# A change to a kernel

A Trainium2 kernel in raw Bass. Each change is traced through the code before it is run; then its result is given, and at the end why.

## The inputs

From the reference program:

~~~python
D_MODEL = 1024
BATCH = 1
SEQ = 256
DEPTH = 1
HG_HEADS = 4
HG_DK = 128
HG_DV = 128
HG_KEY_WIDTH = HG_HEADS * HG_DK
HG_WIDTH = HG_HEADS * HG_DV
HG_CHUNK = 64
MB_HEADS = 8
MB_DH = 64
MB_WIDTH = MB_HEADS * MB_DH
MB_BLOCK = 256
MB_TOPK = 3
MB_QCHUNK = 16
REL_BUCKETS = 32
REL_MAX_DIST = 128
N_GROUPS = 4
EXPERTS_PER_GROUP = 8
N_EXPERTS = N_GROUPS * EXPERTS_PER_GROUP
TOP_K = 2
EXPERT_HIDDEN = 512
MOE_BLOCK = 128
DN_ALPHA = (2.0 * DEPTH) ** 0.25
DN_BETA = (8.0 * DEPTH) ** -0.25
NORM_EPS = 1e-5
IN_SIZES = (HG_KEY_WIDTH, HG_KEY_WIDTH, HG_WIDTH, HG_WIDTH, MB_WIDTH, MB_WIDTH, MB_WIDTH, D_MODEL, D_MODEL)
IN_COLS = sum(IN_SIZES)
DEPTH_2 = 2
FOX_HEADS = 8
FOX_HEAD_DIM = 64
DIFF_HEADS = 4
DIFF_HEAD_DIM = 64
DIFF_V_DIM = 2 * DIFF_HEAD_DIM
FOX_WIDTH = FOX_HEADS * FOX_HEAD_DIM
DIFF_WIDTH = DIFF_HEADS * DIFF_V_DIM
MIX_WIDTH = FOX_WIDTH + DIFF_WIDTH
D_FF = 2816
Q_BLOCK = 128
ROPE_THETA = 10000.0
FFN_RES_WEIGHT = 0.5
IN_COLS_2 = int(sum(IN_SPLITS))
def setup_inputs(seed=0):
    out = dict(first_inputs(seed))
    for name, value in second_inputs(seed + 1).items():
        if name != "x":
            out[name + "_2"] = value
    return out
def setup_inputs(seed=0):
    import zlib
    import numpy as np
    out = dict(_drawn_inputs(seed))
    spreads = {}
    factors = {'lb_logits': 3.875,
     'hg_norm_g': 2.798,
     'rel_bias': 3.114,
     'b_group': 4.058,
     'b_expert': 4.35,
     'ffn1_norm_2': 4.287,
     'lambda_q1_2': 4.528,
     'diff_subln_2': 17.005,
     'ffn2_norm_2': 5.815,
     'final_norm_2': 7.493,
     'mix_norm_2': 2.973,
     'lambda_q2_2': 3.714,
     'lambda_k2_2': 3.305}
    for name, (base, spread) in spreads.items():
        noise = np.random.default_rng([zlib.crc32(name.encode()), seed]).standard_normal(out[name].shape)
        drawn = base * np.exp(spread * noise) if base else spread * noise
        out[name] = __import__('jax').numpy.asarray(drawn.astype(out[name].dtype))
    for name, factor in factors.items():
        out[name] = (out[name] * factor).astype(out[name].dtype)
    return out
~~~

## The kernel

This version passes the check below. Parts that the changes do not touch are left out, as marked.

~~~python
import math
from contextlib import ExitStack
import numpy as np
import concourse.bass as bass
from concourse import mybir
F32 = mybir.dt.float32
F32R = mybir.dt.float32r
I32 = mybir.dt.int32
ALU = mybir.AluOpType
ACT = mybir.ActivationFunctionType
AX = mybir.AxisListType
P = 128
T = 256
TT = T // P
D = 1024
KB = D // P
# ... lines 17 to 19 left out
MB_HEADS = 8
DH = 64
BUCKETS = 32
# ... lines 23 to 28 left out
LAYERS = 2
D_FF = 2816
CHUNKS = D_FF // P
EPS = 1e-5
ALPHA = 2.0 ** 0.25
NEG = -1e30
PER_SLOT = 24
SLOT = PER_SLOT * P
RING = 8
PLACES = (6, 7, 0, 1, 5)
# ... lines 39 to 41 left out
VCOLS = 256
V_SLOTS = 4
T_BLOCKS = 36
FIRST_SLOTS = 16 + 6
EXPERT_SLOTS = 4
MOE_SLOTS = EXPERTS * EXPERT_SLOTS
# ... lines 48 to 53 stand in the diff
MIX_SLOTS = len(MIX_ORDER) + 4
MIX_AT = CHUNKS
FFN2_AT = MIX_AT + MIX_SLOTS
LAYER_SLOTS = FFN2_AT + CHUNKS
# ... lines 58 to 62 left out
FIRST_UNITS = 22
LAYER_UNITS = len(MIX_ORDER)
LOCAL = T
SEEN = (slice(0, P), slice(P, 3 * P))
# ... lines 67 to 73 stand in the diff
ROWS = {"b_router": ROUTED}
def offsets(widths):
    at, out = 0, {}
    for name, width in widths.items():
        out[name] = (at, width)
        at += width
# ... lines 80 to 106 left out
THIRD = SLOT // THIRDS
# ... lines 108 to 126 left out
def program(nc, x_in, first_w, moe_w, layer_w, consts_in, late_in, iota_in, params_in, rows_in, b_v_in, out):
    ctx = ExitStack()
    with ctx:
        def sb(name, shape, dt=F32):
            return ctx.enter_context(nc.sbuf_tensor(name, shape, dt))
# ... lines 132 to 141 left out
        def S(name):
            if name not in sems:
                sems[name] = ctx.enter_context(nc.semaphore(name))
            return sems[name]
        c_at, c_n = offsets(CONSTS)
        late_at, late_n = offsets(LATE)
        p_at, p_n = offsets(PARAMS)
        l_at, l_n = offsets(LAYER_PARAMS)
        r_at, r_n = offsets(ROWS)
        consts = sb("consts", [P, c_n])
        params = sb("params", [P, p_n])
        rows = sb("rows", [1, r_n])
        ring, lo_first, w_hi, lo_last = overlaid("ring", [P, RING, SLOT], 0, {
            "lo_first": (2, SLOT), "w_hi": (HI_BUFS, SLOT), "lo_last": (3, SLOT)}, 0)
        x_t = sb("x_t", [P, KB, T])
        h_t = sb("h_t", [P, KB, T])
        sq = sb("sq", [P, KB, T])
        stat = sb("stat", [P, 4, T])
        vtok = sb("vtok", [P, TT, D])
        probs = sb("probs", [P, 4, TT, T])
        probs_t = sb("probs_t", [P, 2, TT, T])
        small = sb("small", [P, 4, 4, TT])
        meta = sb("meta", [1, 2 * EXPERTS], I32)
        lbs = sb("lbs", [P, 24])
        negb_tile = sb("negb", [P, 12])
        negb = negb_tile[:, 0:4]
        norm_cols = sb("norm_cols", [P, 4 * KB + 2])
        gain_squared, gain_bias, gain_first, bias_squared = (norm_cols[:, KB * i:KB * (i + 1)] for i in range(4))
        bias_sum, bias_mean = norm_cols[:, 4 * KB:4 * KB + 1], norm_cols[:, 4 * KB + 1:4 * KB + 2]
        lams = sb("lams", [P, 8])
# ... lines 172 to 178 stand in the diff
        area, hi_front, _, lo_front, hi_back, lo_back, _, h_hi, h_lo, hid_hi, hid_lo = overlaid(
            "area", [P, AREA], 0,
            {"hi_front": (4, T), "skip_front": (8, T), "lo_front": (4, T), "hi_back": (4, T), "lo_back": (4, T),
             "skip_back": (AREA - SPLIT - 24 * T,),
             "h_hi": (KB, T), "h_lo": (KB, T), "hid_hi": (3, T), "hid_lo": (3, T)}, 0)
# ... lines 184 to 222 left out
        three = carve({"qk": (16, T), "od": (4, T), "ncum": (T,), "ffn": (4, T),
# ... lines 224 to 230 left out
        copies = nc.dram_tensor("bias_copies_dram", [P, MB_HEADS * 2 * T], F32, kind="Internal").ap()
        ps = [ctx.enter_context(nc.psum_tensor(f"bank{i}", [P, 512], F32)) for i in range(8)]
# ... lines 233 to 267 left out
        def late(name):
# ... lines 269 to 289 left out
        GATE_BANKS = ((0, 1, 2, 3), MIXED_BANKS)
        PROJECT_BANKS = (0, 1, 6, 0, 1, 0, 1, 0, 1, 0, 1, 0)
        def is_ffn(q):
            return not MIX_AT <= q % LAYER_SLOTS < FFN2_AT
        def ends_update(q):
            return q % LAYER_SLOTS in (CHUNKS - 1, FFN2_AT - 1, LAYER_SLOTS - 1)
        def update_of(q):
            return 3 + 3 * (q // LAYER_SLOTS) + (CHUNKS - 1, FFN2_AT - 1, LAYER_SLOTS - 1).index(q % LAYER_SLOTS)
        def ffn_slots(q):
            return sum(is_ffn(n) for n in range(q + 1))
        def a_part_used(eng, q):
            if q % LAYER_SLOTS == FFN2_AT - 1:
                eng.wait_ge(S("wide_done"), PAIRS * update_of(q))
            else:
                eng.wait_ge(S("a_used"), sum(n % LAYER_SLOTS != FFN2_AT - 1 for n in range(q + 1)))
        def slot_consumed(eng, q):
# ... lines 306 to 309 left out
            else:
                eng.wait_ge(S("b_used"), sum(is_ffn(n) and not ends_update(n) for n in range(q + 1)))
        def lo_of(q):
            place = PLACES[q % len(PLACES)]
            return lo_first[:, place, :] if place < 2 else lo_last[:, place - 5, :]
# ... lines 315 to 320 stand in the diff
        layer_full = [S(f"layer_full{i}") for i in range(len(PLACES))]
        moe_full = ring_full + [layer_full[i] for i in AREA_FULL]
        third_landed = layer_full[0], layer_full[4], ring_full[RING - 1]
        def moe_slot(m):
            return ring[:, MOE_RING[m], :] if m < RING else area[:, (m - RING) * SLOT:(m - RING + 1) * SLOT]
        def moe_fills(m):
            return 16 * FIRST_FULL[AREA_FULL[m - RING]] if m >= RING else 16 * (m == RING - 1)
        diff_stat = ffs[:, 3, 0, :]
# ... lines 329 to 334 left out
        def _(sp):
            def fill(m, src):
                sp.dma_start(moe_slot(m), src).then_inc(moe_full[m], 16)
            def slot_of(w, at):
                return w[bass.ds(at, 1)].rearrange("a p n -> (a p) n")
            sp.dma_start(x_t[:], x_in).then_inc(S("x_loaded"), 16)
            for n in range(FIRST_SLOTS):
                if n == 0:
                    for i, landed in enumerate(third_landed):
                        cols = slice(THIRD * i, THIRD * (i + 1))
                        sp.dma_start(first_raw(0)[:, cols], first_w[0][:, cols]).then_inc(landed, 16)
                    sp.dma_start(params[:], params_in).then_inc(S("params_loaded"), 16)
# ... lines 347 to 355 left out
            sp.wait_ge(S("hi_a_ready"), first_split(FIRST_SLOTS - 2))
# ... lines 357 to 382 left out
            for q in range(LAYERS * LAYER_SLOTS):
# ... lines 384 to 388 left out
                sp.dma_start(ring[:, PLACES[at], :], layer_w[q]).then_inc(layer_full[at], 16)
                layer, n = divmod(q - len(PLACES), LAYER_SLOTS)
                for i in PARTNERS_AFTER.get(n - MIX_AT, ()):
                    pair = slice(2 * i, 2 * i + 2)
                    sp.wait_ge(S("qk_read"), PAIRED * layer + i + 1)
                    for b in range(P // 32):
                        to, of = slice(32 * b, 32 * b + 32), slice(32 * (b ^ 1), 32 * (b ^ 1) + 32)
                        sp.dma_start(partner[to, pair, :], qk[of, pair, :]).then_inc(partner_landed[i % 2], 16)
# ... lines 397 to 402 left out
        def _(pool):
# ... lines 404 to 413 left out
            src = bass.AP(tensor=copies.tensor, offset=P - 1, ap=[[rows_of - 1, P], [2 * T, MB_HEADS], [1, LOCAL]])
            pool.dma_start(bias, src).then_inc(S("bias_loaded"), 16)
# ... lines 416 to 475 left out
            pool.dma_start(three["late"], late_in).then_inc(S("late_loaded"), 16)
# ... lines 477 to 486 left out
        def _(pe):
            def half(bank, i, parts=P):
                return ps[bank][0:parts, i * T:(i + 1) * T]
# ... lines 490 to 525 left out
            def product(out_ap, a_hi, a_lo, b_hi, b_lo, start, stop, **flags):
                pe.matmul(out_ap, a_hi, b_hi, start=start, stop=False, **flags)
                pe.matmul(out_ap, a_hi, b_lo, start=False, stop=False, **flags)
                return pe.matmul(out_ap, a_lo, b_hi, start=False, stop=stop, **flags)
# ... lines 530 to 592 left out
            def hg_out():
# ... lines 594 to 596 left out
                for h in range(HG_HEADS):
                    bank = 4 + h // 2
# ... lines 599 to 655 left out
            def column_block(u, side, i, out_ap):
                n, at = slot_of_block(i), i % 3 * KB
                if i == 0:
# ... lines 659 to 661 left out
                    pe.wait_ge(S("hi_a_ready"), 1)
                    for k in range(KB):
                        pe.wait_ge(S("h_ready"), k + 1)
                        cols = slice(k * P, (k + 1) * P)
# ... lines 666 to 671 left out
                for k in range(KB):
                    cols = slice((at + k) * P, (at + k + 1) * P)
# ... lines 674 to 684 left out
            def value_block(u, i):
                n, v = V_FIRST + i, V_ORDER[i]
                pe.wait_ge(S("lo_a_ready"), first_split(n))
                for j in range(TT):
                    tokens = slice(j * P, (j + 1) * P)
                    pe.matmul(half(unit_bank(u), j), ones[0:1, :], b_v[:, v * VCOLS:(v + 1) * VCOLS],
                              start=True, stop=False)
                    for k in range(KB):
                        cols = slice(k * VCOLS, (k + 1) * VCOLS)
# ... lines 694 to 769 left out
            pe.matmul(half(0, 0), ones, x_t[:, KB - 1, :], start=False, stop=True).then_inc(S("sum_ready"), 1)
# ... lines 771 to 837 left out
            def expert(turn, held):
# ... lines 839 to 842 left out
                with pe.Fori(0, passes) as w:
# ... lines 844 to 858 left out
                    for k in range(KB):
                        weights = expert_weights(n0, k * D, turn)
                        tokens = picked_t[:, k % 2, k // 2 * WIN:(k // 2 + 1) * WIN]
# ... lines 862 to 880 left out
                    for k in range(4):
                        weights = expert_weights(n0, (KB + k) * D, turn)
                        tokens = two["hid_t"][:, k * WIN:(k + 1) * WIN]
# ... lines 884 to 897 left out
            def norm_sum(value):
                pe.wait_ge(S("sq_summed"), value - 1)
                pe.matmul(half(4, 0), ones, sq[:, 0, :], start=True, stop=True).then_inc(S("sum_ready"), 1)
# ... lines 901 to 905 left out
            def swiglu(layer, f):
# ... lines 907 to 909 left out
                def gate_up(c):
                    q, bank = at + c, GATE_BANKS[f][c % 4]
# ... lines 912 to 922 left out
                    m.then_inc(S("a_used"), 1)
# ... lines 924 to 942 left out
            def mixer(layer):
                at = LAYER_SLOTS * layer + MIX_AT
                value = 3 * layer + 2
                def evacuated(name):
                    if name[0] == "v":
                        pe.wait_ge(S("v_read"), V_SLOTS * layer + VALUES_AT.index(name) + 1)
                    else:
                        pe.wait_ge(S("qk_read"), PAIRED * layer + HEADS_AT.index(name) + 1)
                def project(u):
                    q, bank = at + u, PROJECT_BANKS[u]
                    pe.wait_ge(S("lo_a_ready"), FIRST_SPLIT + q + 1)
                    if bank in PROJECT_BANKS[:u]:
                        evacuated(MIX_ORDER[max(n for n in range(u) if PROJECT_BANKS[n] == bank)])
                    order = [(part, k) for part in range(2) for k in range(KB)]
                    for part, k in sorted(order, key=lambda n: n[1]) if u == 0 else order:
                        if u == 0 and part == 0:
                            block_ready(value, k)
                        if u == 1 and part == 1 and k == 0:
# ... lines 961 to 982 stand in the diff
                        m = pe.matmul(ps[5][:, j:j + 1], stat[0:1, 3, j * P:(j + 1) * P], ones[0:1, 0:1],
                                      start=True, stop=True)
                    m.then_inc(S("r_turned"), 1)
                def lam_sum():
                    pe.wait_ge(S("lam_ready"), layer + 1)
                    pe.wait_ge(S("r_tok_ready"), layer + 1)
                    pe.matmul(ps[5][:, 256:258], ones[0:DH, :], lams[0:DH, 0:2], start=True, stop=True)\
                        .then_inc(S("lam_done"), 1)
                def cumulated():
# ... lines 992 to 994 left out
                    for copy in range(2):
                        to = slice(DH * copy, DH * copy + 8)
                        pe.matmul(ps[5][to, 0:P], ffs[:, 5, 0, :], tri, start=True, stop=True)
                        pe.matmul(ps[5][to, P:T], ffs[:, 5, 0, :], ones, start=True, stop=False)
# ... lines 999 to 1007 stand in the diff
                    else:
                        evacuated(f"f{n - 4}")
                    if n == 4:
                        pe.wait_ge(S("ncum_ready"), layer + 1)
                    for j in range(TT):
                        for unit in range(2):
                            rows_of = slice(DH * unit, DH * (unit + 1))
                            m = pe.matmul(ps[2 + unit][:, SEEN[j]], qk[rows_of, 2 * n, j * P:(j + 1) * P],
                                          qk[rows_of, 2 * n + 1, 0:(j + 1) * P], start=True, stop=n < 4)
                        if n >= 4:
                            for unit in range(2):
                                few, h = slice(DH * unit, DH * unit + 8), 2 * (n - 4) + unit
# ... lines 1020 to 1034 left out
                def values(n):
# ... lines 1036 to 1039 left out
                    for i in range(TT):
# ... lines 1041 to 1045 left out
                        else:
                            for unit in range(2):
                                cols = (2 * (n - 4) + unit) * DH
# ... lines 1049 to 1068 left out
                def out_part(k):
# ... lines 1070 to 1084 left out
                    if side and k < KB - 1:
                        m.then_inc(S("a_used"), 1)
# ... lines 1087 to 1136 left out
            for p in range(PAIRS):
                pe.wait_ge(S("sq_ready"), PAIRS * (1 + 3 * LAYERS) + p + 1)
# ... lines 1139 to 1145 left out
        def _(act):
# ... lines 1147 to 1150 left out
            def squares(waited, value):
                for p in range(PAIRS):
# ... lines 1153 to 1155 left out
                    act.activation(sq[:, pair, :], x_t[:, pair, :], ACT.Square).then_inc(S("sq_ready"), 1)
# ... lines 1157 to 1171 left out
            def split_hi(n):
# ... lines 1173 to 1175 left out
                if n < 2:
                    for i in range(THIRDS):
                        if n == 0:
                            act.wait_ge(third_landed[i], 16)
                        cols = slice(THIRD * i, THIRD * (i + 1))
                        act.copy(first_hi(n)[:, cols], first_raw(n)[:, cols]).then_inc(S("hi_a_ready"), 1)
                    return
                cols = slice(0, first_width(n))
                act.copy(first_hi(n)[:, cols], first_raw(n)[:, cols]).then_inc(S("hi_a_ready"), 1)
            act.wait_ge(S("x_loaded"), 16)
            for k in range(KB):
                act.copy(wide_hi(k), x_t[:, k, :]).then_inc(S("h_hi_ready"), 1)
# ... lines 1188 to 1191 left out
            def copy_band():
                act.wait_ge(S("band_done"), SUB)
                act.copy(band_rows, ps[4][:, 0:T]).then_inc(S("band_rows_ready"), 1)
            def copy_levels():
                act.wait_ge(S("level_done"), 4)
                act.wait_ge(S("intra_ready"), 1)
                for m in range(3):
                    n = SUB << m
                    src = ps[(2, 3, 6)[m]][:, :].rearrange("p (h j c l) -> p h j c l", h=4, j=TT, l=n)
# ... lines 1201 to 1211 left out
            def evacuate(u):
# ... lines 1213 to 1217 left out
                else:
                    act.wait_ge(S("proj_done"), 1 + sum((w + 1) % 3 != 2 for kind, w in units[:u] if kind == "t"))
                bank = unit_bank(u)
# ... lines 1221 to 1223 left out
                for side in range(2 if what == "t" else 0):
                    b = BLOCK_ORDER[i + side]
                    src, by = ps[bank][:, side * T:(side + 1) * T], param("b_in", b)
# ... lines 1227 to 1233 left out
                    elif b < 16:
                        m = act.activation(mq[:, b - 12, :], src, ACT.Identity, bias=lbs[:, 8 + b:9 + b],
                                           scale=DH ** -0.5)
# ... lines 1237 to 1243 left out
            def attended_hi(n):
                act.wait_ge(S("score_done"), PAIRS)
                act.wait_ge(S("o_copied"), n + 1)
                act.copy(ab_hi(4 + n), attended[:, n, :]).then_inc(S("h_hi_ready"), 1)
            def hg_hi(i):
                act.wait_ge(S("hg_normed"), i + 1)
                pair = slice(2 * i, 2 * i + 2)
                act.copy(hi_front[:, pair, :], h_t[:, pair, :]).then_inc(S("h_hi_ready"), 1)
            def mixed_wide_hi(j):
                act.wait_ge(S("mixed_ready"), j + 1)
                act.copy(wide_hi(j), sq[:, j, :]).then_inc(S("h_hi_ready"), 1)
# ... lines 1255 to 1324 left out
            for k in range(4):
                act.activation(h_t[:, k, :], x_t[:, k, :], ACT.Copy, scale=param("ln1_g", k)).then_inc(S("router_in"), 1)
# ... lines 1327 to 1334 left out
            act.copy(stat[:, 1, :], ps[1][:, T:2 * T]).then_inc(S("router_in"), 1)
            act.wait_ge(S("x_tok_done"), 1)
            for j in range(TT):
                for i in range(2):
                    m = act.activation(vtok[:, j, i * 512:(i + 1) * 512], ps[4 + 2 * j + i][:, :], ACT.Copy,
                                       scale=r_tok[:, j:j + 1])
# ... lines 1341 to 1345 left out
            with act.Fori(0, EXPERTS) as e:
# ... lines 1347 to 1349 left out
                with act.Fori(0, passes) as w:
                    act.wait_ge(S("picked_done"), before + w + 1)
                    settled(act)
                    act.copy(picked, ps[2][:, 0:T].rearrange("p (s n) -> p s n", s=2)).then_inc(S("picked_ready"), 1)
# ... lines 1354 to 1358 left out
                    act.copy(share_t, ps[2][:, T:2 * T]).then_inc(S("share_t_ready"), 1)
                    act.wait_ge(S("down_done"), before + w + 1)
                    settled(act)
                    act.copy(y, ps[3][:, 0:T].rearrange("p (s n) -> p s n", s=2)).then_inc(S("y_ready"), 1)
            act.copy(lbs[:, 0:1], lbs[:, 4:5]).then_inc(S("moe_done"), 1)
            def hi_a(q):
                if q >= LAYERS * LAYER_SLOTS:
                    return
# ... lines 1367 to 1373 stand in the diff
                act.copy(hi_of(q)[:, part_b], ring[:, PLACES[q % len(PLACES)], part_b]).then_inc(S("hi_b_ready"), 1)
            def square(p):
                pair = slice(2 * p, 2 * p + 2)
                act.activation(sq[:, pair, :], x_t[:, pair, :], ACT.Square).then_inc(S("sq_ready"), 1)
            def tokens_hi(value, q_before):
                for p in range(PAIRS):
                    act.wait_ge(S("x_updates"), PAIRS * (1 + value) + p + 1)
                    if p == 0 and q_before % LAYER_SLOTS != FFN2_AT - 1:
# ... lines 1382 to 1384 left out
                    for k in (2 * p, 2 * p + 1):
                        act.activation(h_hi[:, k, :], x_t[:, k, :], ACT.Copy, scale=norm_gain(value, k))\
# ... lines 1387 to 1393 left out
            def swiglu(layer, f):
                at = LAYER_SLOTS * layer + FFN2_AT * f
# ... lines 1396 to 1403 left out
                else:
                    act.wait_ge(S("var_ready"), 4)
                    act.activation(stat[:, 0, :], stat[:, 1, :], ACT.Sqrt, bias=bias_mean, scale=1.0 / D)\
# ... lines 1407 to 1419 left out
            def second_norm_made(p):
                act.wait_ge(S("scaled"), 4 + KB + p + 1)
                for k in (2 * p, 2 * p + 1):
                    m = act.activation(x_t[:, k, :], x_t[:, k, :], ACT.Identity, scale=param("ln2_g", k),
                                       bias=param("ln2_b", k))
                m.then_inc(S("x_updates"), 1)
            def mixer(layer):
                at = LAYER_SLOTS * layer + MIX_AT
                value = 3 * layer + 2
                def evacuate(u):
                    slot_at = sum(is_ffn(n) or n % LAYER_SLOTS != FFN2_AT - 1 for n in range(at + u + 1))
# ... lines 1431 to 1438 stand in the diff
                    for unit in range(2 * (n % 2), 2 * (n % 2) + 2):
                        for j in range(TT):
                            p = seen[:, unit, SEEN[j]]
# ... lines 1442 to 1444 left out
                def copy_turned(n):
# ... lines 1446 to 1448 left out
                    m = act.copy(pair_t[n % 2][:, 0, 0:3 * P], ps[4][:, 0:3 * P])
                    if n >= 4:
                        m = act.copy(pair_t[n % 2][:, 1, 0:3 * P], ps[5][:, 0:3 * P])
# ... lines 1452 to 1456 left out
                def mixed_hi(lo, hi):
                    act.copy(h_hi[:, lo:hi, :], h_t[:, lo:hi, :]).then_inc(S("mix_hi_ready"), 1)
                tokens_hi(value, at - 1)
                table_for_root()
                hi_a(at + 2)
# ... lines 1462 to 1471 stand in the diff
                act.activation(lams[:, 2:4], ps[5][:, 256:258], ACT.Exp).then_inc(S("lam_exp"), 1)
                hi_a(at + 6)
                exponents(0)
# ... lines 1475 to 1531 left out
            for p in range(PAIRS):
                act.wait_ge(S("x_updates"), PAIRS * (2 + 3 * LAYERS) + p + 1)
# ... lines 1534 to 1536 left out
        def _(dve):
            own = Chain(dve, S("dve_own"))
            tt, ts, stt = dve.tensor_tensor, dve.tensor_scalar, dve.scalar_tensor_tensor
            def over(a, n, where=1):
                v = a.unsqueeze(where)
                return v.to_broadcast([*v.shape[:where], n, *v.shape[where + 1:]])
# ... lines 1543 to 1566 left out
            def split_lo(n):
                if n < 2:
                    for i in range(THIRDS):
                        dve.wait_ge(S("hi_a_ready"), first_split(n, i))
                        cols = slice(THIRD * i, THIRD * (i + 1))
# ... lines 1572 to 1574 left out
                dve.wait_ge(S("hi_a_ready"), first_split(n))
                cols = slice(0, first_width(n))
# ... lines 1577 to 1609 left out
            def tokens_lo(value, k):
                dve.wait_ge(S("h_hi_ready"), FIRST_H + KB * (value - 1) + k + 1)
                if value == 1:
                    stt(h_lo[:, k, :], h_t[:, k, :], first_bias[:, k:k + 1], h_hi[:, k, :].bitcast(F32),
                        ALU.add, ALU.subtract).then_inc(S("h_ready"), 1)
# ... lines 1615 to 1627 stand in the diff
                tt(lo_of(q)[:, part_b], ring[:, PLACES[q % len(PLACES)], part_b], hi_of(q)[:, part_b].bitcast(F32),
                   ALU.subtract).then_inc(S("lo_b_ready"), 1)
            def factor_of_tokens(bank, sums, n):
                dve.wait_ge(S("sum_ready"), sums)
                ts(r_tok[:], ps[bank][:, 0:TT], 1.0 / D, EPS, ALU.mult, ALU.add).then_inc(S("var_ready"), 1)
                dve.wait_ge(S("std_ready"), n + 1)
                dve.reciprocal(r_tok[:], r_tok[:]).then_inc(S("factor_ready"), 1)
                dve.wait_ge(S("factor_spread"), min(n, 3) + 1)
            def half_of(bank):
                return ps[bank][:, 0:T]
            def second_norm():
                dve.wait_ge(S("x_updates"), 2 * PAIRS)
                own(tt(h_t[:, 2:4, :], x_t[:, 4:6, :], x_t[:, 6:8, :], ALU.add))
                dve.wait_ge(S("x_by_pool"), 3)
                tt(h_t[:, 0:2, :], h_t[:, 0:2, :], h_t[:, 2:4, :], ALU.add).then_inc(S("folded"), 1)
                lo_a(0, slice(0, D))
                dve.wait_ge(S("sum_ready"), 3)
                for p in range(PAIRS):
                    pair = x_t[:, 2 * p:2 * p + 2, :]
                    stt(pair, over(ps[0][:, 0:T], 2), -1.0 / D, pair, ALU.mult, ALU.add).then_inc(S("centred"), 1)
# ... lines 1648 to 1651 left out
                lo_a(0, slice(D, PART_A * P))
                dve.wait_ge(S("sum_ready"), 4)
                ts(r_tok[:], ps[1][:, 0:TT], 1.0 / D, EPS, ALU.mult, ALU.add).then_inc(S("var_ready"), 1)
                dve.wait_ge(S("std_ready"), 3)
                dve.reciprocal(r_tok[:], r_tok[:]).then_inc(S("factor_ready"), 1)
# ... lines 1657 to 1676 left out
            def residual_scaled(p):
                pair = x_t[:, 2 * p:2 * p + 2, :]
                tt(pair, pair, over(stat[:, 2, :], 2), ALU.mult).then_inc(S("scaled"), 1)
            dve.wait_ge(S("x_loaded"), 16)
            for k in range(KB):
                dve.wait_ge(S("h_hi_ready"), k + 1)
                tt(wide_lo(k), x_t[:, k, :], wide_hi(k).bitcast(F32), ALU.subtract).then_inc(S("h_ready"), 1)
# ... lines 1684 to 1788 left out
            def mix(j):
# ... lines 1790 to 1883 left out
            for p in range(PAIRS):
                pair = x_t[:, 2 * p:2 * p + 2, :]
                stt(pair, over(ps[0][:, 0:T], 2), -1.0 / D, pair, ALU.mult, ALU.add).then_inc(S("centred"), 1)
# ... lines 1887 to 1893 left out
            for k in range(4, KB):
                ts(h_t[:, k, :], x_t[:, k, :], param("ln1_g", k), None, ALU.mult).then_inc(S("scaled"), 1)
            dve.wait_ge(S("sum_ready"), 2)
            ts(r_tok[:], ps[1][:, 0:TT], 1.0 / D, EPS, ALU.mult, ALU.add).then_inc(S("var_ready"), 1)
            dve.wait_ge(S("std_ready"), 2)
            dve.reciprocal(r_tok[:], r_tok[:]).then_inc(S("factor_ready"), 1)
# ... lines 1900 to 1907 left out
            top1, top2, den, w1, w2 = (routing[:, a:a + TT] for a in (616, 618, 620, 622, 624))
# ... lines 1909 to 1923 left out
            tt(shifted, lg, over(gmax, GROUPS, 2), ALU.subtract).then_inc(S("group_shifted"), 1)
# ... lines 1925 to 1966 left out
            with dve.Fori(0, EXPERTS) as e:
# ... lines 1968 to 1970 left out
                with dve.Fori(0, passes_r) as w:
                    first = nc.s_assert_within(w * P, 0, (WINDOWS - 1) * P,
                                               skip_runtime_bounds_check_because="an expert has at most T tokens")
# ... lines 1974 to 1984 left out
                    by_block = params[:, p_at["ln1_b"][0]:p_at["ln1_b"][0] + KB].rearrange("p (g s) -> p s g", s=2)
                    tt(picked_t.rearrange("p s (g n) -> p s g n", n=WIN),
                       ps[1][:, P:3 * P].rearrange("p (s g n) -> p s g n", s=2, n=WIN), over(by_block, WIN, 3), ALU.add)\
# ... lines 1988 to 1991 left out
                    dve.wait_ge(S("hid_turned"), before + w + 1)
                    settled(dve)
                    dve.tensor_copy(two["hid_t"], ps[1][:, 0:P]).then_inc(S("hid_t_ready"), 1)
            dve.wait_ge(S("x_by_pool"), 2)
# ... lines 1996 to 2005 stand in the diff
                m.then_inc(S("lam_ready"), 1)
                tt(lams[:, 5:6], gain(layer, "subln", 0), lam_init(layer, 1), ALU.mult)
            def swiglu(layer, f):
                at = LAYER_SLOTS * layer + FFN2_AT * f
                value = 3 * layer + 1 + 2 * f
                if at:
                    squares_summed(value)
                    lo_a(at + 2)
# ... lines 2014 to 2016 left out
                for c in range(CHUNKS):
                    n, bank = CHUNKS * (2 * layer + f) + c, GATE_BANKS[f][c % 4]
                    dve.wait_ge(S("a_used"), sum(i % LAYER_SLOTS != FFN2_AT - 1 for i in range(at + c + 1)))
                    sg, hid = gated[:, n % 2, :], hidden[:, n % 2, :]
                    tt(sg, ps[bank][:, 0:T], stat[:, 3, :], ALU.mult).then_inc(S("gate_scaled"), 1)
# ... lines 2022 to 2025 left out
                    own(tt(hid, sg, ps[bank][:, T:2 * T], ALU.mult))
# ... lines 2027 to 2029 left out
                    if c:
                        lo_a(at + c + 2)
# ... lines 2032 to 2035 left out
            def mixer(layer):
                at = LAYER_SLOTS * layer + MIX_AT
                value = 3 * layer + 2
                def evacuate(u):
                    dve.wait_ge(S("a_used"), sum(n % LAYER_SLOTS != FFN2_AT - 1 for n in range(at + u + 1)))
# ... lines 2041 to 2085 left out
                def diff_norm(i):
                    dve.wait_ge(S("od_factors"), 2 * layer + i + 1)
                    pair = slice(2 * i, 2 * i + 2)
                    stt(h_t[:, pair, :], od[:, pair, :], lams[:, 5:6], halves(7), ALU.mult, ALU.mult)\
                        .then_inc(S("diff_made"), 1)
                def mixed_lo(n, lo, hi):
                    dve.wait_ge(S("mix_hi_ready"), 5 * layer + n)
                    tt(h_lo[:, lo:hi, :], h_t[:, lo:hi, :], h_hi[:, lo:hi, :].bitcast(F32), ALU.subtract)\
                        .then_inc(S("mix_in_ready"), 1)
                squares_summed(value)
                lo_a(at + 2)
# ... lines 2097 to 2099 left out
                lo_a(at + 3)
                evacuate(0)
                evacuate(1)
                lo_a(at + 4)
# ... lines 2104 to 2113 stand in the diff
                stt(ffs[:, 1, :, :], z, -1.0, z, ALU.mult, ALU.min).then_inc(S("forget_shifted"), 1)
                rope(0)
                lo_a(at + 5)
                evacuate(3)
# ... lines 2118 to 2120 left out
                stt(ffs[:, 5, :, :], z, 0.0, ffs[:, 4, :, :], ALU.min, ALU.subtract).then_inc(S("log_f_ready"), 1)
                dve.wait_ge(S("lam_exp"), layer + 1)
                own(stt(lams[:, 4:5], lams[:, 3:4], lam_init(layer, 0), lams[:, 2:3], ALU.subtract, ALU.subtract))
                reciprocals(0)
                lo_a(at + 6)
# ... lines 2126 to 2129 left out
                lo_a(at + 7)
# ... lines 2131 to 2134 left out
                for copy in range(2):
                    to = slice(DH * copy, DH * copy + 8)
                    m = ts(ncum[to, :], ps[5][to, 0:T], -1.0, None, ALU.mult)
# ... lines 2138 to 2194 left out
def constant_tables():
# ... lines 2196 to 2198 left out
    half = BUCKETS // 2
# ... lines 2200 to 2220 left out
    causal = np.concatenate([np.where(t[None, :(j + 1) * P] <= (idx + j * P)[:, None], 0.0, NEG)
                             for j in range(TT)], 1)
    late = {"cos": np.tile(np.cos(angle).T, (2, 1)), "sin": sign[:, None] * np.tile(np.sin(angle).T, (2, 1)),
# ... lines 2224 to 2231 left out
def flat(*parts):
    return np.concatenate([p.reshape(P, -1) for p in parts], axis=1)
def slots(a, n):
    full = np.zeros((P, n * SLOT), np.float32)
    full[:, :a.shape[1]] = a
    return full.reshape(P, n, SLOT).transpose(1, 0, 2)
def token_major(w):
    out = []
    for v in range(w.shape[1] // VCOLS):
        part = w[:, v * VCOLS:(v + 1) * VCOLS].reshape(KB, P, VCOLS).transpose(1, 0, 2)
# ... lines 2242 to 2245 left out
FORGET = slice(3 * MB_HEADS * DH, 3 * MB_HEADS * DH + 8)
def layouts(i):
    w, b = i["w_in"][0], i["b_in"][0]
    at = {}
# ... lines 2250 to 2252 left out
        at[name] = slice(first, first + n)
        first += n
    early, later = ("q", "f", "g"), ("mq", "mk", "ga", "gb")
    blocks = slots(flat(*[sub_blocks(w[:, at[n]]) for n in ("q", "f", "mq", "mk", "g", "ga", "gb")]), T_BLOCKS // 3)
    value_slots = token_major(np.concatenate([w[:, at["v"]], w[:, at["mv"]]], axis=1))
    ab = np.concatenate([sub_blocks(i["w_proj_a"][0]), sub_blocks(i["w_proj_b"][0])], axis=2)
    router = np.concatenate([i["w_group"][0], i["w_expert"][0]], axis=1).reshape(KB, P, ROUTED).transpose(1, 0, 2)
    first_w = np.concatenate([
        blocks[:V_FIRST], value_slots[list(V_ORDER)], blocks[V_FIRST:],
        slots(flat(ab, sub_blocks(i["w_out"][0]), router), 6)])
    moe_w = np.empty((MOE_SLOTS, P, SLOT), np.float32)
    for e in range(EXPERTS):
        up = i["w_gate_up"][0, e].reshape(KB, P, 2, GROUP, P).transpose(1, 0, 3, 2, 4)
        down = i["w_down"][0, e].reshape(4, P, D).transpose(1, 0, 2)
        moe_w[4 * e:4 * e + 4] = slots(flat(up, down), 4)
    layer_w = np.empty((LAYERS * LAYER_SLOTS, P, SLOT), np.float32)
    for n in range(LAYERS):
        at_n = n * LAYER_SLOTS
        for first, name in ((0, "ffn1"), (FFN2_AT, "ffn2")):
            gu, down = i[f"{name}_w_gate_up_2"][n], i[f"{name}_w_down_2"][n]
            gate, up = sub_blocks(gu[:, :D_FF]), sub_blocks(gu[:, D_FF:])
            for c in range(CHUNKS):
                layer_w[at_n + first + c] = flat(gate[:, c], up[:, c], down[c * P:(c + 1) * P])
        w2 = i["w_in_2"][n]
        fq, fk, fv, _, dq, dk, dv = np.split(w2, np.cumsum([512, 512, 512, 8, 512, 512]), axis=1)
        v = token_major(np.concatenate([fv, dv], axis=1))
        heads = {"d": (sub_blocks(dq), sub_blocks(dk)), "f": (sub_blocks(fq), sub_blocks(fk))}
        w_out = i["w_out_2"][n].reshape(KB, P, D)
# ... lines 2281 to 2286 stand in the diff
    b_in = np.concatenate([columns(b[at[n]]) for n in early + later], axis=1)
    rel = np.zeros((P, MB_HEADS), np.float32)
    rel[:BUCKETS] = i["rel_bias"]
    per_layer = []
    for n in range(LAYERS):
# ... lines 2292 to 2296 left out
    params = np.concatenate([
        b_in, columns(i["lb_logits"][0]), columns(i["lb_logits"][1]), columns(i["hg_norm_g"][0]),
        columns(i["ln1_g"][0]), columns(i["ln1_b"][0]), columns(i["ln2_g"][0]), columns(i["ln2_b"][0]),
        rel, columns(i["final_norm_2"]), *per_layer], axis=1)
    rows = np.concatenate([i["b_group"][0], i["b_expert"][0]])[None]
# ... lines 2302 to 2310 stand in the diff
    import concourse.bacc as bacc
    from concourse.bass_utils import run_bass_kernel_spmd
    nc = bacc.Bacc("TRN2", target_bir_lowering=False, num_devices=1)
    arrays = {f"{name}_dram": np.ascontiguousarray(a)
# ... lines 2315 to 2320 left out
    return np.ascontiguousarray(y.transpose(1, 0, 2).reshape(D, T).T).reshape(1, T, D)
~~~

## The check

Each version is built for the chip and then run in the instruction-level simulator with its race detector on. The run must end, and the outputs must be finite and agree with the reference within bounds. A version can fail by a data race, a semaphore race, a deadlock, NaN or inf, wrong values, a read of memory that it has not written, or a refusal by the build. The simulator fills memory that was never written with NaN and refuses most reads of bytes that still belong to an earlier tile. The race detector takes semaphore waits and drains, with what follows from them, as order. Queue order serves between TensorE's matmuls and transposes, except in the row-tile case below; on another engine it does not order a compute instruction's write after an earlier compute instruction's read, whatever the distance. It also counts as data races, when nothing orders them, two engines on one PSUM bank and 32-partition quadrant, reads included; two matmuls from different row tiles of one tiling mode into one bank and quadrant; and two Pool instructions in which different Q7 cores both read or both write the same 16 partitions, the cores being counted from each operand's start partition. A wait on an engine's compute instruction covers its earlier compute instructions. Most reads of SBUF or PSUM bytes last written under another tensor's name are refused, padding included.

## Change 1, to the kernel above

~~~diff
--- before.py
+++ after.py
@@ -48,6 +48,8 @@
 WIN = 32
 PAIRED = 8
 MIX_ORDER = ("d0", "d1", "v2", "d2", "d3", "f0", "f1", "v3", "f2", "f3", "v0", "v1")
+WITH_FORGET = MIX_ORDER.index("v2")
+FORGET_BANKS = (6, 7)
 HEADS_AT = ("d0", "d1", "d2", "d3", "f0", "f1", "f2", "f3")
 VALUES_AT = ("v2", "v3", "v0", "v1")
 PARTNERS_AFTER = {1: (0, 1), 3: (2,), 4: (3,)}
@@ -67,7 +69,7 @@
 CONSTS = {"ident": P, "ones": P, "tri": P, "tri_strict": P, "band": SUB * SUB,
           "blk": P // SUB, "one_row": 2 * WIN - 1, "rev_group": GROUPS, "rev_expert": EXPERTS, "bucket": T,
           "lam_init": 2 * LAYERS, "full": WINDOWS - 1}
-LATE = {"cos": T, "sin": T, "causal": 3 * P, "forget": LAYERS * KB * 8, "fbias": LAYERS * 8}
+LATE = {"cos": T, "sin": T, "causal": 3 * P, "fbias": LAYERS * 8}
 PARAMS = {"b_in": T_BLOCKS, "lb": 8, "hg_g": 4, "ln1_g": 8, "ln1_b": 8, "ln2_g": 8, "ln2_b": 8,
           "rel": 8, "final": 8, "layers": LAYERS * 29}
 LAYER_PARAMS = {"ffn1": 8, "mix": 8, "ffn2": 8, "subln": 1, "lam": 4}
@@ -172,7 +174,6 @@
         ffs = sb("ffs", [P, 6, TT, 8])
         band = sb("band", [P, 8, SUB])
         decays = sb("decays", [P, 2, 4 * NSUB])
-        forget_w = sb("forget_w", [P, KB, 8])
         r_tok = sb("r_tok", [P, TT])
         AREA = 13824
         SPLIT = 2 * (KB + 3) * T
@@ -315,6 +316,9 @@
         def hi_of(q):
             return w_hi[:, q % HI_BUFS, :]
         part_a, part_b = slice(0, PART_A * P), slice(PART_A * P, SLOT)
+        values_forget = slice(0, KB * (VCOLS + 8))
+        def a_part(q):
+            return values_forget if q % LAYER_SLOTS == MIX_AT + WITH_FORGET else part_a
         EXPERT_SLOT_USED = ("expert_slot0_used", "expert_slot1_used", "expert_slot2_used", "down_done")
         def settled(eng):
             eng.sem_inc(S("waits_passed"), 1)
@@ -961,22 +965,15 @@
                             norm_sum(value)
                         first = part == k == 0 if u == 0 else k == 0
                         if MIX_ORDER[u][0] == "v":
-                            tokens, cols = slice(part * P, (part + 1) * P), slice(k * VCOLS, (k + 1) * VCOLS)
-                            m = product(half(bank, part), h_hi[:, k, tokens], h_lo[:, k, tokens],
+                            width = VCOLS + 8 if u == WITH_FORGET else VCOLS
+                            tokens, cols = slice(part * P, (part + 1) * P), slice(k * width, (k + 1) * width)
+                            to = ps[FORGET_BANKS[part]][:, 0:width] if u == WITH_FORGET else half(bank, part)
+                            m = product(to, h_hi[:, k, tokens], h_lo[:, k, tokens],
                                         hi_of(q)[:, cols], lo_of(q)[:, cols], start=first, stop=k == KB - 1)
                         else:
                             m = weight_product(half(bank, part), q, (part * KB + k) * P, h_hi[:, k, :], h_lo[:, k, :],
                                                start=first, stop=k == KB - 1, skip_group_check=True)
-                        if u == 1:
-                            forget(part, k)
                     m.then_inc(S("a_used"), 1)
-                def forget(j, k):
-                    if j == k == 0:
-                        pe.wait_ge(S("forget_w_ready"), layer + 1)
-                    m = pe.matmul(ps[3][:, j * 8:j * 8 + 8], x_t[:, k, j * P:(j + 1) * P], forget_w[:, k, :],
-                                  start=k == 0, stop=k == KB - 1)
-                    if j == TT - 1 and k == KB - 1:
-                        m.then_inc(S("forget_done"), 1)
                 def factor_per_token():
                     pe.wait_ge(S("r_ready"), layer + 1)
                     for j in range(TT):
@@ -999,9 +996,7 @@
                         m = pe.matmul(ps[5][to, P:T], ffs[:, 5, 1, :], tri, start=False, stop=True)
                     m.then_inc(S("cum_done"), 1)
                 def score(n):
-                    if n == 0:
-                        pe.wait_ge(S("forget_shifted"), layer + 1)
-                    else:
+                    if n:
                         pe.wait_ge(S("pair_read"), PAIRED * layer + n)
                     if n < 4:
                         pe.wait_ge(S("rope_done"), 4 * layer + n + 1)
@@ -1367,7 +1362,8 @@
                 act.wait_ge(layer_full[q % len(PLACES)], 16 * (LAYER_FULL[q % len(PLACES)] + q // len(PLACES) + 1))
                 if q >= HI_BUFS:
                     a_part_used(act, q - HI_BUFS)
-                act.copy(hi_of(q)[:, part_a], ring[:, PLACES[q % len(PLACES)], part_a]).then_inc(S("hi_a_ready"), 1)
+                cols = a_part(q)
+                act.copy(hi_of(q)[:, cols], ring[:, PLACES[q % len(PLACES)], cols]).then_inc(S("hi_a_ready"), 1)
             def hi_b(q):
                 if q >= HI_BUFS and is_ffn(q - HI_BUFS):
                     slot_consumed(act, q - HI_BUFS)
@@ -1431,8 +1427,9 @@
                     act.wait_ge(S("a_used"), slot_at)
                     i = int(MIX_ORDER[u][1])
                     for j in range(TT):
-                        m = act.activation(vtok[:, j, i * VCOLS:(i + 1) * VCOLS],
-                                           ps[PROJECT_BANKS[u]][:, j * T:(j + 1) * T], ACT.Copy, scale=r_tok[:, j:j + 1])
+                        src = ps[FORGET_BANKS[j]][:, 0:VCOLS] if u == WITH_FORGET else \
+                            ps[PROJECT_BANKS[u]][:, j * T:(j + 1) * T]
+                        m = act.activation(vtok[:, j, i * VCOLS:(i + 1) * VCOLS], src, ACT.Copy, scale=r_tok[:, j:j + 1])
                     m.then_inc(S("v_read"), 1)
                 def exponents(n):
                     act.wait_ge(S("pair_shifted"), PAIRED * layer + n + 1)
@@ -1462,10 +1459,9 @@
                 norm_root(value, ACT.Exp)
                 hi_a(at + 3)
                 hi_a(at + 4)
-                act.wait_ge(S("r_tok_ready"), layer + 1)
+                act.wait_ge(S("forget_shifted"), layer + 1)
                 evacuate(2)
                 hi_a(at + 5)
-                act.wait_ge(S("forget_shifted"), layer + 1)
                 own(act.activation(ffs[:, 2, :, :], ffs[:, 1, :, :], ACT.Exp))
                 act.activation(ffs[:, 4, :, :], ffs[:, 2, :, :], ACT.Ln, bias=1.0).then_inc(S("forget_log"), 1)
                 act.wait_ge(S("lam_done"), layer + 1)
@@ -1615,13 +1611,14 @@
                     return
                 stt(h_lo[:, k, :], x_t[:, k, :], norm_gain(value, k), h_hi[:, k, :].bitcast(F32),
                     ALU.mult, ALU.subtract).then_inc(S("h_ready"), 1)
-            def lo_a(q, cols=part_a):
+            def lo_a(q, cols=None):
                 if q >= LAYERS * LAYER_SLOTS:
                     return
+                cols = cols or a_part(q)
                 dve.wait_ge(S("hi_a_ready"), FIRST_SPLIT + q + 1)
                 m = tt(lo_of(q)[:, cols], ring[:, PLACES[q % len(PLACES)], cols], hi_of(q)[:, cols].bitcast(F32),
                        ALU.subtract)
-                if cols.stop == part_a.stop:
+                if cols.stop == a_part(q).stop:
                     m.then_inc(S("lo_a_ready"), 1)
             def lo_b(q):
                 dve.wait_ge(S("hi_b_ready"), ffn_slots(q))
@@ -1996,10 +1993,6 @@
             residual(2, ALPHA, 1.0)
             second_norm()
             def layer_constants(layer):
-                at = late_at["forget"][0] + KB * 8 * layer
-                gains = params[:, p_at["layers"][0] + l_n * layer + l_at["mix"][0]:][:, 0:KB]
-                tt(forget_w[:], three["late"][:, at:at + KB * 8].rearrange("p (k h) -> p k h", k=KB),
-                   over(gains, 8, 2), ALU.mult).then_inc(S("forget_w_ready"), 1)
                 for i in range(2):
                     m = tt(lams[0:DH, i:i + 1], gain(layer, "lam", 2 * i)[0:DH], gain(layer, "lam", 2 * i + 1)[0:DH],
                            ALU.mult)
@@ -2104,10 +2097,10 @@
                 dve.wait_ge(S("r_turned"), layer + 1)
                 dve.tensor_copy(r_tok[:], ps[5][:, 0:TT]).then_inc(S("r_tok_ready"), 1)
                 dve.wait_ge(S("r_tok_ready"), layer + 1)
-                dve.wait_ge(S("forget_done"), layer + 1)
+                dve.wait_ge(S("a_used"), sum(n % LAYER_SLOTS != FFN2_AT - 1 for n in range(at + WITH_FORGET + 1)))
                 z, b_at = ffs[:, 0, :, :], 8 * layer
                 for j in range(TT):
-                    m = stt(ffs[:, 0, j, :], ps[3][:, 8 * j:8 * j + 8], r_tok[:, j:j + 1],
+                    m = stt(ffs[:, 0, j, :], ps[FORGET_BANKS[j]][:, VCOLS:VCOLS + 8], r_tok[:, j:j + 1],
                             late("fbias")[:, b_at:b_at + 8], ALU.mult, ALU.add)
                     own.mark(m)
                 own.wait()
@@ -2281,6 +2274,10 @@
         m = at_n + MIX_AT
         for u, (what, j) in enumerate(MIX_ORDER):
             j = int(j)
+            if u == WITH_FORGET:
+                both = np.concatenate([dv[:, (j - 2) * VCOLS:(j - 1) * VCOLS], w2[:, FORGET]], axis=1)
+                layer_w[m + u] = slots(flat(both.reshape(KB, P, VCOLS + 8).transpose(1, 0, 2)), 1)[0]
+                continue
             layer_w[m + u] = v[j] if what == "v" else slots(flat(heads[what][0][:, j], heads[what][1][:, j]), 1)[0]
         for j, ks in enumerate(((4, 5), (6, 7), (0, 1), (2, 3))):
             layer_w[m + LAYER_UNITS + j] = slots(flat(*[w_out[k] for k in ks]), 1)[0]
@@ -2302,9 +2299,7 @@
     b_v = np.concatenate([b[at["v"]], b[at["mv"]]])[None]
     x = i["x"][0].T.reshape(KB, P, T).transpose(1, 0, 2)
     consts, late, iota = constant_tables()
-    late = np.concatenate([late] + [i["w_in_2"][n][:, FORGET].reshape(KB, P, 8).transpose(1, 0, 2).reshape(P, -1)
-                                    for n in range(LAYERS)]
-                          + [np.tile(i["forget_bias_2"].reshape(1, -1), (P, 1))], axis=1)
+    late = np.concatenate([late] + [np.tile(i["forget_bias_2"].reshape(1, -1), (P, 1))], axis=1)
     return {"x": x, "first_w": first_w, "moe_w": moe_w, "layer_w": layer_w, "consts": consts, "late": late,
             "iota": iota, "params": params, "rows": rows, "b_v": b_v}
 def kernel(**inputs):
~~~

### Trace

1. The diff, in order.
- Constants: `WITH_FORGET = MIX_ORDER.index("v2")` = 2; `FORGET_BANKS = (6, 7)`.
- `LATE` loses its `forget` columns; `forget_w` leaves SBUF.
- `values_forget = slice(0, 8*264)` = 0:2112 and `a_part(q)`.
- `project`: unit 2 writes `ps[6][:, 0:264]` and `ps[7][:, 0:264]`; the `forget` matmuls into bank 3 go, with `forget_w_ready` and `forget_done`.
- `score(0)` loses its `forget_shifted` wait.
- `hi_a` and `lo_a` take `a_part(q)`; the ACT `evacuate` reads banks 6 and 7.
- ACT waits on `forget_shifted` before `evacuate(2)` instead of `r_tok_ready`.
- `layer_constants` loses one multiply; the gate read moves to columns 256:264, behind `a_used`.
- Host: slot 2 of the mixer gets 264-wide rows; `late` loses the forget weights.

2. Host layout. For "v2", j = 2, so `dv[:, 0:256]` is joined with `w2[:, 1536:1544]`. The split points are 512, 1024, 1536, 1544, so these are the eight forget columns; `token_major` of `[fv, dv]` makes block 2 the first 256 columns of `dv`, the same values. `both.reshape(KB, P, 264).transpose(1, 0, 2)` is flattened to 2112 columns and padded by `slots` to 3072. Row block k starts at k*264; k = 0 gives 0:264, k = 3 gives 792:1056, k = 7 gives 1848:2112. `project` uses `slice(k * width, (k + 1) * width)` with width 264. The layouts agree.

3. Arithmetic. The old product used `x_t` times weights scaled by the `mix` gain, then `r_tok`. Now `h_hi`/`h_lo` hold x times `norm_gain(value, k)`, and the weights are raw. The gain is counted once, and `r_tok[:, j:j+1]` still multiplies in the `stt`. The three-term product keeps all but the lo·lo part, as the value columns already do. No factor is lost.

4. PSUM shape and flags. 264 fp32 is 1056 bytes, inside a 2 KiB bank. `order` runs part 0 with k = 0..7, then part 1; `first` is k == 0, so each bank gets one start. The Trainium skill's PSUM page says a `first_mm` clears the bank's bits over the quadrants written; each part has its own bank, so part 1 clears nothing of part 0.

5. Does the wider slice trample part_b of a weight buffer? SLOT is 3072; the FFN slot is gate 8, up 8, down 8 blocks, so `part_b` starts at 2048 and 2048:2112 is new territory. `hi_a` waits only `a_part_used`, which for an FFN predecessor says nothing about the down weights. `hi_a(at + 2)`, though, stands after `tokens_hi(value, at - 1)`, which waits `x_updates` for every pair. Those updates carry FFN1's completed down products, so PE reads of every FFN1 part_b, and the DVE `lo_b` feeding them, are past. `lo_a(at + 2)` waits `hi_a_ready` and follows that. The early write is ordered.

6. The other direction: can a later `hi_b` overwrite 2048:2112 before PE has read it? No `hi_b` runs for mixer slots, and FFN2's first comes after ACT has passed many later `a_used` waits (`hi_a(at + 5)` onward). The ring refill uses `slot_consumed`, whose branch for mixer slots is left out; the last matmul of unit 2 carries the `a_used` increment, after all 264-column reads. Nothing printed breaks that side.

7. Written bytes. ACT writes `hi_of(q)[:, 0:2112]` from the DMA-filled ring slot; DVE writes the same columns of `lo_of(q)`; PE reads up to 2112. For the split call `lo_a(0, slice(0, D))`, `cols.stop` 1024 is not 2048, no increment; `slice(D, PART_A*P)` increments once. For q = at + 2, stop equals stop, one increment. Counts of `lo_a_ready` are kept.

8. Bank 7 before unit 2. Its earlier accumulations lie in the preceding FFN; their readers finish before `x_updates`, and project(0) needs `block_ready(value, k)`, made from `x_updates`. So PE is ordered behind those reads. `norm_sum` uses bank 4, the turn and lambda sums bank 5. Inside the mixer, output lines of `values` are left out, but the first `values` needs `pair_t` copies that ACT issues after `evacuate(2)`; a wait on them covers ACT's read, which itself followed DVE's.

9. DVE and ACT both read banks 6 and 7. The PSUM page makes two engines on one bank and quadrant an error, reads included. DVE reads columns 256:264, and its later `stt` incrementing `forget_shifted` follows `own.wait()`. ACT waits `forget_shifted` before `evacuate(2)`, so the reads cannot overlap. The removed `r_tok_ready` wait is implied, since DVE waited on it before the gate read.

10. Removed waits. `score(0)` once waited because forget sums sat in bank 3. That bank now has no forget data, and `rope_done` for n = 0 comes from `rope(0)`, which DVE issues after `forget_shifted`. Older bank 2 and 3 readers belong to the FFN or the earlier layer, behind `x_updates`. The removed `layer_constants` lines contained no wait, so `late_loaded` waits are untouched; `lam_ready` still has its producer.

11. Could the new waits form a cycle? DVE's gate wait needs project(2). That needs `lo_a(at + 2)`, issued earlier on DVE, and `hi_a(at + 2)`, earlier on ACT. DVE before the gate needs `hi_a(at + 4)`, which ACT issues before its new wait. ACT then waits for `forget_shifted`, which needs PE and DVE only. `hi_a(at + 5)` stays after `evacuate(2)`. PE's call order around project(2) is left out; `factor_per_token` and `lam_sum` need only `r_ready`, `lam_ready` and `r_tok_ready`, on either side of it. `score(0)` ahead of unit 2 would block, but nothing printed shows that order.

12. Operands: `stt` takes one PSUM tensor, a [P,1] scalar and an SBUF tensor, legal for VectorE. `a_used` target for u = 2 counts the slots through at + 2, matching the increment order.

13. Forecast: a pass. The riskiest new access is the write of columns 2048:2112 over an FFN down part, closed by `act.wait_ge(S("x_updates"), PAIRS * (1 + value) + p + 1)` ahead of `hi_a(at + 2)`; the two-engine reads of banks 6 and 7 are closed by the `forget_shifted` wait. The remaining doubt is PE's unseen call order.

Verdict before the run: it passes the check (chance of passing: 84 in 100).

### Result

The version passed the check. It also gave the right result on a Trainium2 chip.

## Why change 1 passed

A near version failed with a data race:

~~~text
PsumBankConflict: PSUM bank conflict (core 0): DVE READ(bank6) and the earlier Activation READ(bank6) both use PSUM bank 6, partitions 0-31, and nothing orders them: the earlier instruction is Activation instruction #387 and engine DVE is only synchronized with Activation instructions through #386.
Prior Instruction I-12781 : ACT Activation wait:S[a_used]>=25 out=[dt.float32@vtok_set+512:[[2048, 128], [1, 256]]] in=[dt.float32@bank6_set:[[512, 128], [1, 256]], 0, dt.float32@r_tok_set:[[2, 128], [1, 1]], 0] func=ActivationFunctionType.Copy 
[cut]
~~~

From that version to this one:

~~~diff
--- before.py
+++ after.py
@@ -1460,8 +1460,7 @@
                 hi_a(at + 3)
                 hi_a(at + 4)
-                act.wait_ge(S("r_tok_ready"), layer + 1)
+                act.wait_ge(S("forget_shifted"), layer + 1)
                 evacuate(2)
                 hi_a(at + 5)
-                act.wait_ge(S("forget_shifted"), layer + 1)
                 own(act.activation(ffs[:, 2, :, :], ffs[:, 1, :, :], ACT.Exp))
                 act.activation(ffs[:, 4, :, :], ffs[:, 2, :, :], ACT.Ln, bias=1.0).then_inc(S("forget_log"), 1)
~~~

The easiest place to break is the reading of bank 6. Unit 2 leaves the value columns and the forget columns in one bank per token half. ACT's `evacuate(2)` reads `ps[FORGET_BANKS[j]][:, 0:VCOLS]`, and DVE's gate `stt` reads `ps[FORGET_BANKS[j]][:, VCOLS:VCOLS + 8]`.

Both wait for the same `a_used` count, 25 in layer 0, so that wait orders each after PE but not against the other. Disjoint columns do not help: the stated check counts two engines on one bank and quadrant, reads included, and the Trainium skill's PSUM page says the same of the hardware.

The near version had ACT wait on `r_tok_ready`, which DVE increments before its gate reads. Its message names exactly this: DVE READ(bank6) against an Activation READ of 256 columns of bank 6, waiting `S[a_used]>=25` and scaled by `r_tok`, with nothing ordering them.

Here `act.wait_ge(S("forget_shifted"), layer + 1)` precedes `evacuate(2)`. DVE increments that semaphore on the `stt` into `ffs[:, 1, :, :]`, issued after both gate reads and `own.wait()`. The same wait covers bank 7. It also implies the dropped wait, because DVE itself waits for `r_tok_ready` before the gate.

The trace in hindsight. The forecast was right. Step 9 decided it: it found the two-engine reads of banks 6 and 7 and closed them with `forget_shifted`, although step 13 ranked the column 2048:2112 write as riskier.

Step 5 has one false phrase: "`hi_a` waits only `a_part_used`". The printed code also waits on `layer_full[q % len(PLACES)]`; the closing by `x_updates` is unaffected.

Step 5's 2048 rests on an unprinted `PART_A`, inferred from the slot layout. Steps 6, 8, 10 and 11 lean on left-out lines: `slot_consumed`, the `values` body, the `rope` body and PE's call order. The passing run settles the doubt about a deadlock from that order in the simulator, and the reported chip run gave the right result.

To carry over. When a change puts results for two engines in one PSUM bank and quadrant, check that the second reader waits, directly or through another engine's waits, on something its partner increments only once its own read is complete, since a shared wait on the producer does not order the two reads.
